# A change to a kernel

A Trainium2 kernel in raw Bass. Each change is traced through the code before it is run; then its result is given, and at the end why.

## The inputs

From the reference program:

~~~python
D_MODEL = 1024
BATCH = 1
SEQ = 2048
DEPTH = 1
DEC_BATCH = 1
DEC_SEQ = 32
PAST_LEN = 1024
CHUNK = 64
D_MIX = D_MODEL
ML_HEADS = 4
ML_DIM = 128
ML_WIDTH = ML_HEADS * ML_DIM
SB_HEADS = 8
SB_DIM = 64
SB_WIDTH = SB_HEADS * SB_DIM
Q_BLOCK = 128
D_FF = 2816
CONV_W = 3
EPS = 1e-6
SPLIT_SIZES = (ML_WIDTH, ML_WIDTH, ML_WIDTH, ML_WIDTH, ML_HEADS, ML_HEADS, SB_WIDTH, SB_WIDTH, SB_WIDTH)
D_IN = 4 * ML_WIDTH + 2 * ML_HEADS + 3 * SB_WIDTH
kernel_name = "hymba_mlstm_stickbreaking_convffn_step"
_drawn_inputs = setup_inputs
def setup_inputs(seed: int = 0) -> dict:
    key = jax.random.key(seed)
    ks = jax.random.split(key, 32)
    nrm = lambda k, shape: jax.random.normal(k, shape, jnp.float32)
    return {
        "x_prompt": nrm(ks[0], (BATCH, SEQ, D_MODEL)),
        "x_sample": nrm(ks[1], (DEC_BATCH, DEC_SEQ, D_MODEL)),
        "c_prompt": nrm(ks[2], (BATCH, D_MODEL)),
        "c_sample": nrm(ks[3], (DEC_BATCH, D_MODEL)),
        "state_mlstm_c": 0.1 * nrm(ks[4], (DEPTH, DEC_BATCH, ML_HEADS, ML_DIM, ML_DIM)),
        "state_mlstm_n": 0.5 * nrm(ks[5], (DEPTH, DEC_BATCH, ML_HEADS, ML_DIM)),
        "state_mlstm_m": 0.5 * nrm(ks[6], (DEPTH, DEC_BATCH, ML_HEADS)),
        "cache_sb_k": nrm(ks[7], (DEPTH, DEC_BATCH, PAST_LEN, SB_HEADS, SB_DIM)),
        "cache_sb_v": nrm(ks[8], (DEPTH, DEC_BATCH, PAST_LEN, SB_HEADS, SB_DIM)),
        "state_ffn_conv": nrm(ks[9], (DEPTH, DEC_BATCH, CONV_W - 1, 2 * D_FF)),
        "w_ada": 0.5 * D_MODEL ** -0.5 * nrm(ks[10], (DEPTH, D_MODEL, 6 * D_MODEL)),
        "b_ada": 0.01 * nrm(ks[11], (DEPTH, 6 * D_MODEL)),
        "norm1_w": 1.0 + 0.02 * nrm(ks[12], (DEPTH, D_MODEL)),
        "w_in": D_MODEL ** -0.5 * nrm(ks[13], (DEPTH, D_MODEL, D_IN)),
        "b_ig": 0.1 * nrm(ks[14], (DEPTH, ML_HEADS)),
        "b_fg": 3.0 + 0.5 * nrm(ks[15], (DEPTH, ML_HEADS)),
        "ml_norm_w": 1.0 + 0.02 * nrm(ks[16], (DEPTH, ML_HEADS, ML_DIM)),
        "sb_q_norm_w": 1.0 + 0.02 * nrm(ks[17], (DEPTH, SB_DIM)),
        "sb_k_norm_w": 1.0 + 0.02 * nrm(ks[18], (DEPTH, SB_DIM)),
        "sb_out_norm_w": 1.0 + 0.02 * nrm(ks[19], (DEPTH, SB_WIDTH)),
        "w_out": D_MIX ** -0.5 * nrm(ks[20], (DEPTH, D_MIX, D_MODEL)),
        "norm2_w": 1.0 + 0.02 * nrm(ks[21], (DEPTH, D_MODEL)),
        "w_up": D_MODEL ** -0.5 * nrm(ks[22], (DEPTH, D_MODEL, 2 * D_FF)),
        "w_conv": CONV_W ** -0.5 * nrm(ks[23], (DEPTH, CONV_W, 2 * D_FF)),
        "b_conv": 0.01 * nrm(ks[24], (DEPTH, 2 * D_FF)),
        "w_down": D_FF ** -0.5 * nrm(ks[25], (DEPTH, D_FF, D_MODEL)),
    }
def setup_inputs(seed=0):
    import zlib
    import numpy as np
    out = dict(_drawn_inputs(seed))
    spreads = {}
    factors = {'cache_sb_k': 4.362,
     'b_fg': 2.693,
     'ml_norm_w': 8.0,
     'sb_q_norm_w': 8.0,
     'sb_k_norm_w': 2.823,
     'sb_out_norm_w': 8.0,
     'norm2_w': 2.784,
     'b_conv': 8.0}
    for name, (base, spread) in spreads.items():
        noise = np.random.default_rng([zlib.crc32(name.encode()), seed]).standard_normal(out[name].shape)
        drawn = base * np.exp(spread * noise) if base else spread * noise
        out[name] = __import__('jax').numpy.asarray(drawn.astype(out[name].dtype))
    for name, factor in factors.items():
        out[name] = (out[name] * factor).astype(out[name].dtype)
    return out
~~~

## The kernel

This version passes the check below. Parts that the changes do not touch are left out, as marked.

~~~python
from contextlib import ExitStack
import itertools
import numpy as np
import concourse.bass as bass
from concourse import mybir
F32 = mybir.dt.float32
F32R = mybir.dt.float32r
ACT = mybir.ActivationFunctionType
ALU = mybir.AluOpType
AX = mybir.AxisListType
P = 128
D = 1024
KD = D // P
SEQ, DEC, PAST = 2048, 32, 1024
NPT = SEQ // P
NT = NPT + 1
TOK = NT * P
MH, MD = 4, 128
SH, SD = 8, 64
W5 = 512
# ... lines 21 to 25 left out
NMOD = 2 * KD
# ... lines 27 to 33 left out
def at_least(eng, sem, value):
    if not (isinstance(value, int) and value <= 0):
        eng.wait_ge(sem, value)
def tok(t):
    return bass.ds(t * P, P)
class Kernel:
# ... lines 40 to 42 left out
    def sem(self, name):
        self.nsem += 1
        self.own.append(self.nc.alloc_semaphore(f"{name}_{self.nsem}"))
        return self.own[-1]
# ... lines 47 to 50 left out
    def sems(self, *names):
        return [self.sem(n) for n in names]
# ... lines 53 to 55 left out
def sbuf(nc, ctx, name, shape, dt=F32):
    return ctx.enter_context(nc.sbuf_tensor(name, shape, dt))
def psum(nc, ctx, name, shape):
    return ctx.enter_context(nc.psum_tensor(name, shape, F32))
# ... lines 60 to 66 left out
def turns_of_four(eng, body):
    for t in range(4):
        body(Turn(t, t, 0))
    with eng.Fori(1, NPT // 4 - 1) as q:
        for j in range(4):
# ... lines 72 to 78 stand in the diff
    for dst, which, flip in ((K[:, b], 1, 0), (Q[:, b, 0], 0, 0), (Q[:, b, 1], 0, 1)):
        for half in range(2):
            yield dst[half * SD:(half + 1) * SD], d["qk_T"][which, half ^ flip, h, :, 0:SEQ]
def front(k, c, gc, dec, Q, K):
# ... lines 83 to 88 left out
    NR, NW, NS, NB, NX = 2, 12, 3, 4, 3
    AHEAD = NW - KD
    BY_ACT = 4
    HN = MH * NT
    last = NT - 1
    spans = [(n * W5, W5) for n in range(SEQ // W5)] + [(SEQ, P)]
    thirds = ((0, 172), (172, 342), (342, W5))
    c_in = k.sem("c_loaded")
# ... lines 97 to 103 stand in the diff
    raw_in = [k.sem(f"w_raw_loaded{n}") for n in range(NR)]
    w_low_dve = k.sem("w_low_by_dve")
    w_high, w_low, w_used, summed, taken = k.sems("w_high", "w_low", "w_used", "projected", "psum_taken")
    stored = [k.sem(f"proj_stored{n}") for n in range(NS)]
# ... lines 108 to 110 left out
    turn_stored = [k.sem("turn_stored0"), k.sem("turn_stored1")]
    sample_copied, sample_joined = k.sems("sample_copied", "sample_joined")
    first_in = k.sem("first_head_loaded")
    wg_high, wg_low, gates_summed, gates_taken, pad_stored = k.sems(
        "wg_high", "wg_low", "gates_summed", "gates_taken", "pad_stored")
    gates_stored = [k.sem(f"gates_stored{n}") for n in range(3)]
# ... lines 117 to 123 left out
    with ExitStack() as s:
        with ExitStack() as early:
            h_plain = [sbuf(nc, early, f"h1_plain{n}", [P, KD, TOK]) for n in range(2)]
# ... lines 127 to 153 stand in the diff
        block = s.enter_context(nc.Block())
        ada = h_plain[1][:, :, 0:4 * W5]
        bias, rows = h_plain[0][0:2, 0, 0:4 * W5], h_plain[0][0:2, 1, 0:4 * W5]
        x = lambda t: xs[:, t % NX]
        junk = xs[:, NX]
        xT = lambda t: R[:, 2 * (t % 2):2 * (t % 2) + 2].rearrange("p b n -> p (b n)")
        which = lambda t: slice(int(t == NPT), int(t == NPT) + 1)
        h_raw = lambda t: h_plain[1][:, :, tok(t)]
# ... lines 162 to 165 left out
        grow = lambda n: turnbuf[0:HN, n // 4, n % 4 * P:(n % 4 + 1) * P].bitcast(F32)
        IG, FG, AB, LF, B, RUN, M, U, G, W0, W1, W2 = (grow(n) for n in range(12))
        init, cut_b = ends[:, 0], ends[:, 1]
        end_a, end_b, end_m, before = (row[0:1, 0:HN].rearrange("o (h n) -> o h n", n=NT) for row in (FG, AB, LF, W1))
# ... lines 170 to 173 left out
        def weight(q, part):
            slot = q % NW
            return ring[:, slot, part] if slot < KD else late[:, slot - KD, part]
# ... lines 177 to 184 left out
        def _(sp):
            def load_x(t):
                at_least(sp, x_turned, t - NX + 1)
                sp.dma_start(x(t), d["x_all"][tok(t), :]).then_inc(x_in[t % NX], 16)
            def load_w(q):
                g, kk = divmod(q, KD)
                if q >= NR:
                    low_ready(sp, q - NR)
                sp.dma_start(raw[:, q % NR], d["w_in7"][ORDER[g], kk * P:(kk + 1) * P, :]).then_inc(raw_in[q % NR], 16)
            def store(n):
# ... lines 195 to 199 left out
                sp.dma_start(d["proj_out"][ORDER[g], tok(t), :], stage[:, n % NS]).then_inc(stored[n % NS], 16)
            def load_first_head():
# ... lines 202 to 205 left out
                for q in range(NQ - NR, NQ):
                    low_ready(sp, q)
                for n, (dst, src) in enumerate(head_parts(d, Q, K, 0)):
# ... lines 209 to 222 stand in the diff
                store(t)
                if t == last - 2:
                    for q in range(KD + NR, NW):
                        load_w(q)
            for q in range(NW, 2 * KD):
                load_w(q)
            for g in range(1, NG):
                for t in range(NT):
                    if t % 2 == 0 and t // 2 < AHEAD + NR and g + 1 < NG:
                        load_w((g + 1) * KD + t // 2)
                    if t == last and g + 1 < NG:
                        for kk in range(AHEAD + NR, KD):
                            load_w((g + 1) * KD + kk)
# ... lines 236 to 242 left out
        def _(act):
            copy = lambda to, at: nc.scalar.activation(to, at, ACT.Copy)
            def spread(t):
                act.wait_ge(x_in[t % NX], 16 * (t // NX) + 16)
                at_least(act, x_scaled, t - NX + 1)
                nc.scalar.activation(junk, x(t), ACT.Square, accum_out=st[:, t % NX, 0:1]).then_inc(squared, 1)
                act.wait_ge(squared, t + 1)
                nc.scalar.activation(st[:, t % NX, 1:2], st[:, t % NX, 0:1], ACT.Sqrt, bias=c["eps"][:],
                                     scale=1.0 / D).then_inc(std1_ready, 1)
            def split(q):
                act.wait_ge(raw_in[q % NR], 16 * (q // NR) + 16)
# ... lines 254 to 261 left out
                copy(weight(q, 0), raw[:, q % NR]).then_inc(w_high, 1)
            def shift(t):
# ... lines 264 to 271 left out
                copy(hH[:, :, tok(t)], h_raw(t)).then_inc(h_high, 1)
            def take(n):
# ... lines 274 to 284 left out
                copy(stage[:, n % NS], acc[:, n % NB]).then_inc(sample_copied, 1)
# ... lines 286 to 292 left out
            def take_turned(m):
# ... lines 294 to 297 left out
                copy(qH(m), pT).then_inc(turn_taken, 1)
# ... lines 299 to 312 left out
            act.dma_start(bias, d["b_ada"][:, 0:4 * W5].to_broadcast([2, 4 * W5])).then_inc(small_in, 16)
            act.dma_start(n1[:], d["norm1_T"]).then_inc(small_in, 16)
            act.dma_start(c["norm2"][:], d["norm2_T"]).then_inc(small_in, 16)
            act.dma_start(wg[:], d["w_gate"].rearrange("(k p) n -> p k n", p=P)).then_inc(small_in, 16)
# ... lines 317 to 331 stand in the diff
                        split(q)
                take(t)
                if t + 2 < NT:
                    shift(t + 2)
                if t + 4 < NT:
                    spread(t + 4)
            for q in range(NW, 2 * KD):
                split(q)
            for g in range(1, NG):
                for t in range(NT):
# ... lines 342 to 345 left out
                    if t == last and g + 1 < NG:
# ... lines 347 to 358 left out
        def _(dve):
            v = nc.vector
            def scale_rows(t):
                dve.wait_ge(std1_ready, t + 1)
                v.reciprocal(st[:, t % NX, 2:3], st[:, t % NX, 1:2]).then_inc(rstd1_ready, 1)
                dve.wait_ge(rstd1_ready, t + 1)
                v.tensor_scalar(x(t), x(t), st[:, t % NX, 2:3], None, ALU.mult).then_inc(x_scaled, 1)
# ... lines 366 to 371 left out
            def gate_log():
# ... lines 373 to 381 left out
                v.scalar_tensor_tensor(out=LF, in0=FG, scalar=0.0, in1=AB, op0=ALU.min, op1=ALU.subtract).then_inc(lf_ready, 1)
# ... lines 383 to 385 left out
            def gate_ends():
                dve.wait_ge(ends_turned, 1)
                v.tensor_copy(flat(end_a), R[0:1, 0, 0:HN]).then_inc(ends_taken, 1)
                v.tensor_copy(flat(end_b), R[0:1, 0, P:P + HN]).then_inc(ends_taken, 1)
# ... lines 390 to 403 left out
            def gate_rows():
                dve.wait_ge(before_turned, 1)
                v.tensor_copy(gcol[:, 0:1], R[0:HN, 1, 0:1]).then_inc(before_taken, 1)
                dve.wait_ge(before_taken, 1)
                v.scalar_tensor_tensor(out=M, in0=B, scalar=gcol[:, 0:1], in1=RUN, op0=ALU.add, op1=ALU.max).then_inc(m_ready, 1)
                v.tensor_tensor(G, IG, B, ALU.subtract).then_inc(u_ready, 1)
                dve.wait_ge(m_ready, 1)
                v.tensor_tensor(U, B, M, ALU.subtract).then_inc(u_ready, 1)
                dve.wait_ge(u_ready, 2)
                v.tensor_copy(gcol[:, 1:2], U[:, P - 1:P]).then_inc(dl_ready, 1)
            def gate_columns():
                dve.wait_ge(w_ready, 3)
                v.tensor_scalar(dd[:], c["ident"][0:HN, 0:HN], W0[:, P - 1:P], -1.0, ALU.mult, ALU.mult).then_inc(diag_ready, 1)
                dve.wait_ge(w_turned, 1)
                for q in range(3):
                    src = R[:, 2, q * P:q * P + HN].rearrange("p (h n) -> p n h", h=MH)
                    v.tensor_copy(gc[:, :, q, :], src).then_inc(cols_taken, 1)
                dve.wait_ge(dec_summed, 1)
                v.tensor_copy(dec[:], R[:, 3, 0:HN].rearrange("p (h n) -> p n h", h=MH)).then_inc(cols_taken, 1)
            def turned_low(m):
                dve.wait_ge(turn_taken, m + 1)
                at_least(dve, low_stored, 16 * m)
                v.tensor_tensor(qL, pT, qH(m).bitcast(F32), ALU.subtract).then_inc(turn_low, 1)
            def split_lows(g):
                for q in range((g + 1) * KD, (g + 2) * KD):
                    if by_dve(q):
                        dve.wait_ge(w_high, q + 1)
                        v.tensor_tensor(weight(q, 1), raw[:, q % NR], weight(q, 0).bitcast(F32), ALU.subtract).then_inc(w_low_dve, 1)
            def join_sample(g):
# ... lines 433 to 437 left out
                v.tensor_tensor(at, at, acc[DEC:2 * DEC, n % NB], ALU.add).then_inc(taken if ORDER[g] != 4 else sample_joined, 1)
            def norm(m):
                n = FIRST + m
                if n % NT == last:
                    join_sample(n // NT)
                part = stage[:, n % NS]
                heads = part.rearrange("p (h e) -> p h e", e=SD)
                dve.wait_ge(taken, n + 1)
                v.tensor_tensor(sq[:, m % 2], part, part, ALU.mult).then_inc(squares, 1)
                dve.wait_ge(squares, m + 1)
                v.tensor_reduce(nst[:, m % 2, 0], sq[:, m % 2].rearrange("p (h e) -> p h e", e=SD), AX.X,
                                ALU.add).then_inc(reduced, 1)
                dve.wait_ge(std_ready, m + 1)
                v.reciprocal(nst[:, m % 2, 2], nst[:, m % 2, 1]).then_inc(rstd_ready, 1)
                dve.wait_ge(rstd_ready, m + 1)
                v.tensor_tensor(heads, heads, nst[:, m % 2, 2].unsqueeze(2).to_broadcast([P, SH, SD]),
                                ALU.mult).then_inc(scaled, 1)
                dve.wait_ge(scaled, m + 1)
                g = m // NT
# ... lines 457 to 467 stand in the diff
                for e, (a, b) in enumerate(thirds):
                    at = slice(n * W5 + a, n * W5 + b)
                    op = v.tensor_tensor(rows[:, at], acc[32 * e:32 * e + 2, n, a:b], bias[:, at], ALU.add)
                op.then_inc(rows_ready, 1)
            dve.wait_ge(mod_turned, 1)
            v.tensor_copy(c["mod"][:, 0:NMOD], acc[:, 0, 0:2 * NMOD].rearrange("p (j c) -> p j c", c=2)).then_inc(mod_ready, 1)
            dve.wait_ge(mod_ready, 1)
            v.tensor_scalar(c["A1"][:], c["mod"][:, KD:2 * KD, :], 1.0, None, ALU.add).then_inc(lead, 1)
            dve.wait_ge(lead, 1)
            v.tensor_tensor(c["A1"][:], c["A1"][:], n1[:].unsqueeze(2).to_broadcast([P, KD, 2]), ALU.mult).then_inc(scale1, 1)
# ... lines 478 to 483 stand in the diff
                if t + 3 < NT:
                    scale_rows(t + 3)
            join_sample(0)
            for n, (a, w) in enumerate(spans):
# ... lines 488 to 510 left out
        def _(pool):
            g_ = nc.gpsimd
            def split_low(q):
                pool.wait_ge(w_high, q + 1)
                g_.tensor_tensor(weight(q, 1), raw[:, q % NR], weight(q, 0).bitcast(F32), ALU.subtract).then_inc(w_low, 1)
            def low(t):
                pool.wait_ge(h_high, t + 1)
                to = hL[:, :, tok(t)] if t < NPT else hH[:, :, SEQ + DEC:SEQ + 2 * DEC]
                own = tok(t) if t < NPT else slice(SEQ, SEQ + DEC)
                g_.tensor_tensor(to, h_plain[1][:, :, own], hH[:, :, own].bitcast(F32), ALU.subtract).then_inc(h_low, 1)
# ... lines 521 to 580 left out
            for g in range(1, NG):
                for t in range(NT):
# ... lines 583 to 589 left out
                    if t == last and g + 1 < NG:
# ... lines 591 to 598 left out
        def _(pe):
            mm_, turn_ = nc.tensor.matmul, nc.tensor.transpose
# ... lines 601 to 604 left out
                for kk in range(KD):
                    op = turn_(xT(t)[:, kk * P:(kk + 1) * P], x(t)[:, kk * P:(kk + 1) * P], c["ident"][:])
                op.then_inc(x_turned, 1)
# ... lines 608 to 615 stand in the diff
                    op.then_inc(mod_summed, 1)
                pe.wait_ge(rows_ready, 4)
                for j in range(NMOD):
                    op = turn_(acc[:, 0, 2 * j:2 * j + 2], rows[:, j * P:(j + 1) * P], c["ident"][0:2, 0:2])
                op.then_inc(mod_turned, 1)
            def project(n):
# ... lines 622 to 637 stand in the diff
                pe.wait_ge(wg_low, 1)
                pe.wait_ge(dve_part, NT)
                pe.wait_ge(act_part, NT)
                for n, (a, w) in enumerate(spans):
                    at_least(pe, gates_taken, 2 * n - 6)
                    w = min(w, SEQ + DEC - a)
                    low, at = (hL, a) if a < SEQ else (hH, a + DEC)
                    for kk in range(KD):
                        at_k = kk // 4 * 64 + kk % 4 * 8
                        both = wgHL[:].rearrange("p a b n -> p (a b n)")[:, at_k:at_k + 40]
                        mm_(R[0:40, n % 4, 0:w], both, hH[:, kk, a:a + w], start=(kk == 0), stop=False,
                            skip_group_check=True)
                        op = mm_(R[0:8, n % 4, 0:w], both[:, 0:8], low[:, kk, at:at + w], start=False, stop=(kk == KD - 1),
                                 skip_group_check=True)
                    op.then_inc(gates_summed, 1)
            def turn_ends():
                pe.wait_ge(run_ready, 2)
                turn_(R[0:1, 0, 0:HN], RUN[:, P - 1:P], c["ident"][0:HN, 0:HN])
                turn_(R[0:1, 0, P:P + HN], B[:, P - 1:P], c["ident"][0:HN, 0:HN]).then_inc(ends_turned, 1)
            def turn_before():
                pe.wait_ge(before_ready, 2)
                turn_(R[0:HN, 1, 0:1], flat(before), c["ident"][0:1, 0:1]).then_inc(before_turned, 1)
            def turn_weights():
# ... lines 661 to 665 left out
                mm_(R[:, 3, 0:HN], c["nones"][0:HN, :], dd[:], start=True, stop=True).then_inc(dec_summed, 1)
# ... lines 667 to 694 left out
def attention(k, c, Q, K, rows0, LG0, RU0):
    nc, d = k.nc, k.d
    W4, NPB1 = 4, NPB + 1
    PROMPT, SAMPLE, KEYS, QUERIES = range(4)
# ... lines 699 to 731 left out
    before = lambda h: sum(items[n][0] == SAMPLE or items[n][1] < h for n in scored if items[n][0] != SAMPLE or h > 3)
    NZ, NX, RB, RS, RA, RC, RO = 3, 2, 4, 8, 8, 4, 4
    qk_in = [k.sem("qk_loaded0"), k.sem("qk_loaded1")]
    rest_in = k.sem("later_keys_loaded")
    v_in = [k.sem("v_loaded0"), k.sem("v_loaded1")]
# ... lines 737 to 741 left out
    taken = [k.sem("turned_taken_by_act"), k.sem("turned_taken_by_dve")]
    stored = [k.sem(f"o_stored{n}") for n in range(RO)]
    rows0_set, rows0_in = k.sems("first_rows_set", "first_rows_loaded")
    with ExitStack() as s:
        S = sbuf(nc, s, "aS", [P, RS, W5])
        C = sbuf(nc, s, "aC", [P, RC, SEQ + 1])
        A = sbuf(nc, s, "aA", [P, RA, W5])
        of = sbuf(nc, s, "aof", [P, RO, 2 * SD])
        OT = sbuf(nc, s, "aOT", [P, 2, 2 * P])
        xq = sbuf(nc, s, "bxq", [P, W5])
        xk = sbuf(nc, s, "bxk", [P, NPB1, W5])
# ... lines 753 to 758 stand in the diff
        sbuf(nc, s, "ak_place", [P, 2 * SEQ])
        halves = sbuf(nc, s, "ahalves", [P, SD])
        far_s = sbuf(nc, s, "bfar", [P, 4, DEC], F32R)
        ofs = sbuf(nc, s, "bof", [P, 2, 4 * SD])
        Z = psum(nc, s, "a_z", [P, NZ, W5])
        X = psum(nc, s, "a_x", [P, NX, W5])
# ... lines 765 to 776 left out
        def last(n):
# ... lines 778 to 791 left out
        def part(ring, depth, n):
# ... lines 793 to 805 left out
        def _(sp):
            def load(h):
                if h == 0:
                    load_values(h)
                    rest = slice(2 * W5, SEQ)
                    for dst, src in itertools.islice(head_parts(d, Q, K, 0), 2):
                        sp.dma_start(dst[:, rest].bitcast(F32), src[:, rest]).then_inc(rest_in, 16)
                else:
                    at_least(sp, z_ready, before(h - 1))
                    for dst, src in head_parts(d, Q, K, h):
                        sp.dma_start(dst.bitcast(F32), src).then_inc(qk_in[h % 2], 16)
# ... lines 817 to 822 left out
            def load_sample():
                own = tok(NPT)
                sp.dma_start(xq[:], d["proj_out"][5, own, :]).then_inc(past_k_in, 16)
                for x, g, cache, sem in ((xk, 6, "past_k", past_k_in), (vs, 3, "past_v", past_v_in)):
                    sp.dma_start(x[:, 0:NPB], d[cache].rearrange("(b p) n -> p b n", p=P)).then_inc(sem, 16)
                    sp.dma_start(x[:, NPB], d["proj_out"][g, own, :]).then_inc(sem, 16)
                sp.wait_ge(sample_set, 3)
                sp.wait_ge(rows0_set, 2)
                for n in range(3):
                    sp.dma_start(rows0[:, n].rearrange("p h e -> p (h e)"), d["proj_out"][n, tok(0), :]).then_inc(rows0_in, 16)
                sp.dma_start(LG0[0:1], d["ug_d"][0:1, :, tok(0)]).then_inc(rows0_in, 16)
                sp.dma_start(RU0[1:2], d["ug_d"][1:2, :, tok(0)]).then_inc(rows0_in, 16)
                sp.dma_start(d["o_d"][SEQ + DEC:, :], ofs[0:P - DEC].rearrange("p h n -> p (h n)")).then_inc(sample_stored, 16)
            def store(n):
                kind, h, i, g = items[n]
                sp.wait_ge(o_taken, both(n) + 1)
                if kind == PROMPT:
                    p = prompt_duo(n) % RO
                    for e, row_ in enumerate(duos[h][names[both(n)][2]]):
                        sp.dma_start(d["o_d"][tok(row_), h * SD:(h + 1) * SD], of[:, p, e * SD:(e + 1) * SD]).then_inc(stored[p], 16)
# ... lines 843 to 858 left out
            for n in range(RO):
                sp.wait_ge(stored[n], 16 * SH * NPT // RO)
# ... lines 861 to 880 left out
        def _(act):
            def passing(n, m):
                act.wait_ge(z_ready, m + 1)
                at_least(act, left_ready, m - RB + 1)
                nc.scalar.activation(part(B, RB, n), part(Z, NZ, n), ACT.Sigmoid, scale=-1.0).then_inc(pass_ready, 1)
            def stopping(n, m):
                if m >= RS:
                    act.wait_ge(turned, scored[m - RS] + 1)
                nc.scalar.activation(part(S, RS, n), part(Z, NZ, n), ACT.Sigmoid).then_inc(stop_ready, 1)
# ... lines 890 to 949 left out
        def _(pool):
# ... lines 951 to 955 left out
            nc.gpsimd.memset(LG0[:], 1.0).then_inc(rows0_set, 1)
            nc.gpsimd.memset(RU0[:], 1.0).then_inc(rows0_set, 1)
# ... lines 958 to 964 left out
        def _(pe):
# ... lines 966 to 991 left out
            def turn(n):
                kind, a, i, g = items[n]
                if kind in (KEYS, QUERIES):
                    pe.wait_ge(past_k_in, 48)
                    src, parts = (xk[:, a] if kind == KEYS else xq), 4
                else:
                    pe.wait_ge(w_ready, rank[n] + 1)
                    src, parts = part(S, RS, n), len(blocks(n))
# ... lines 1000 to 1004 left out
            def av(n, m):
# ... lines 1006 to 1014 left out
                weight = part(A, RA, n)
# ... lines 1016 to 1030 left out
            def turn_out(n, m):
# ... lines 1032 to 1038 left out
                for e, row_ in enumerate(duos[h][names[both(n)][2]]):
                    used = slice(0, SD if row_ == 0 else P)
                    mm = nc.tensor.matmul(O[:, both(n) % 2, 2 * P + e * SD:2 * P + (e + 1) * SD], OT[used, p % 2, e * P:(e + 1) * P],
                                          halves[used], start=True, stop=True, skip_group_check=True)
                mm.then_inc(out_turned, 1)
            for n in steps:
                every(turn, n - 3)
                scores(turn_out, n - 8)
                scores(z, n + 4)
                scores(batch, n - 6)
def mlstm_output_ffn(k, c, gc, dec, rows0, LG0, RU0, upL, o3, res2, y2):
    nc, d = k.nc, k.d
    MA = MD + 1
    qkv_in = [k.sem("qkv_loaded0"), k.sem("qkv_loaded1")]
    ug_in = [k.sem("ug_loaded0"), k.sem("ug_loaded1")]
    stored = [k.sem("h_stored0"), k.sem("h_stored1")]
    (ones_ready, state_in, k_scaled, q_weighted, v_ready, vw_ready, turned, q_taken, k_taken, qw_taken, d_ready, s_ready,
# ... lines 1056 to 1061 left out
    w_in = [k.sem("w_ada_loaded0"), k.sem("w_ada_loaded1")]
    wo_in = [k.sem("w_out_loaded0"), k.sem("w_out_loaded1")]
# ... lines 1064 to 1068 left out
    y_in = [k.sem(f"tile_loaded{n}") for n in range(4)]
    res_in = [k.sem("residual_loaded0"), k.sem("residual_loaded1")]
    x1_stored = [k.sem("x1_stored0"), k.sem("x1_stored1")]
    h2_stored = [k.sem("h2_stored0"), k.sem("h2_stored1")]
# ... lines 1073 to 1079 left out
    NV = 5
# ... lines 1081 to 1091 left out
    NR = 8
# ... lines 1093 to 1096 left out
    raw_in = [k.sem("w_up_loaded0"), k.sem("w_up_loaded1")]
    h_in = [k.sem(f"h2_loaded{n}") for n in range(NV)]
    row_in = [k.sem(f"w_down_loaded{n}") for n in range(NR)]
    act_in = [k.sem(f"act_loaded{n}") for n in range(3)]
    x_in = [k.sem("x1_loaded0"), k.sem("x1_loaded1")]
    y_stored = [k.sem("y_stored0"), k.sem("y_stored1")]
    second_low = [k.sem("second_w_low_even"), k.sem("second_w_low_odd")]
# ... lines 1104 to 1108 left out
    groups_in = [k.sem(f"w_down_group_loaded{n}") for n in range(5)]
# ... lines 1110 to 1114 left out
    with ExitStack() as s:
# ... lines 1116 to 1118 left out
        with ExitStack() as over:
            xT = psum(nc, over, "exT", [P, D])
            yT = psum(nc, over, "eyT", [P, D])
            acc = psum(nc, over, "eacc", [P, 2, D])
# ... lines 1123 to 1155 left out
        o_at = lambda j: o3[:] if j == 3 else o[:, j]
# ... lines 1157 to 1160 left out
        with ExitStack() as over:
# ... lines 1162 to 1165 left out
        with ExitStack() as over:
            yH = sbuf(nc, over, "eyH", [P, 2, KD, P], F32R)
            yL = sbuf(nc, over, "eyL", [P, 2, KD, P], F32R)
            gate = sbuf(nc, over, "egate", [P, 2, D])
            mix = sbuf(nc, over, "emix", [P, 2, D])
            res = sbuf(nc, over, "ex", [P, 2, D])
            xn = sbuf(nc, over, "exn", [P, 2, D])
            h2 = sbuf(nc, over, "eh2", [P, 2, KD, P])
            h[0] = sbuf(nc, over, "fh0", [P, 2, KD, WT], F32R)
            raw = sbuf(nc, over, "fraw", [P, 2, KD, P])
            upH = sbuf(nc, over, "fwH", [P, 2, KD, P], F32R)
        with ExitStack() as over:
            sbuf(nc, over, "fskip5", [P, LATER])
            freed[0] = sbuf(nc, over, "dfreed0", [P, RANGE], F32R)
            rows18 = sbuf(nc, over, "drows18", [P, 2, 2, W5], F32R)
            down_gate = sbuf(nc, over, "dgate", [P, 2, D])
        with ExitStack() as over:
            sbuf(nc, over, "fskip6", [P, LATER])
            freed_plain[0] = sbuf(nc, over, "dfreed_plain0", [P, RANGE])
            rows18_plain = sbuf(nc, over, "drows18_plain", [P, 2, 2, W5])
        wa = sbuf(nc, s, "mwa", [P, 2, KD, 2 * P])
        mod_rows = sbuf(nc, s, "mmod_rows", [2, NM * P])
        x = [rows0, sbuf(nc, s, "mx1", [P, 3, MH, MD])]
        LG = [LG0, sbuf(nc, s, "mLG1", [2, MH, P])]
        RU = [RU0, sbuf(nc, s, "mRU1", [2, MH, P])]
        ks = sbuf(nc, s, "mks", [P, 2, MH, MD])
# ... lines 1192 to 1194 left out
        T = sbuf(nc, s, "mT", [P, 2, 3, MH, P])
# ... lines 1196 to 1223 left out
        hH = [h[w][:, 0] for w in range(NV)]
        hL = [h[w][:, 1] for w in range(NV)]
# ... lines 1226 to 1255 left out
        def cols(n):
# ... lines 1257 to 1259 left out
        def _(sp):
            def load(i):
                at_least(sp, y_turned, i.t - 3)
                sp.dma_start(y[:, i.j, 0:W5], d["h_d"][tok(i.t), :]).then_inc(y_in[i.j], 16)
                sp.dma_start(y[:, i.j, W5:], d["o_d"][tok(i.t), :]).then_inc(y_in[i.j], 16)
                sp.dma_start(o_at(i.j), d["proj_out"][4, tok(i.t), :]).then_inc(y_in[i.j], 16)
            def residual(i):
                at_least(sp, x1_ready, i.t - 1)
                sp.dma_start(res[:, i.u], d["x_all"][tok(i.t), :]).then_inc(res_in[i.u], 16)
# ... lines 1269 to 1293 left out
            def store_tiles(a, b, sem):
                sp.dma_start(d["act_d"][a:b, :, LAST, :].rearrange("t p e -> p t e"),
                             V[:, 0, a * P:b * P].rearrange("p (t e) -> p t e", e=P)).then_inc(sem, 16)
# ... lines 1297 to 1300 left out
            def second_row(kk):
                if kk >= NR:
                    sp.wait_ge(second_low[kk % 2], (kk - NR) // 2 + 1)
                sp.dma_start(ring[kk % NR], d["w_down"][kk * P:(kk + 1) * P, W5:]).then_inc(row_in[kk % NR], 16)
# ... lines 1305 to 1307 left out
            def load_x(n):
                at_least(sp, out_ready, n - 1)
                sp.dma_start(res2[:, n % 2], d["x1_d"][tok(n % NT), cols(n)]).then_inc(x_in[n % 2], 16)
            def load_h(w):
                for u in range(2):
                    sp.wait_ge(h2_stored[u], 16 * len(range(u, covered(w), 2)))
                sp.dma_start(hL[w].bitcast(F32), d["h2_d"][:, :, window(w)]).then_inc(h_in[w], 16)
            sp.dma_start(C[1][:], d["c_init"]).then_inc(state_in, 16)
            sp.dma_start(mod_rows[:], d["b_ada"][:, NMOD * P:].to_broadcast([2, NM * P])).then_inc(bias_in, 16)
            def body(t, u, r, first):
# ... lines 1318 to 1321 left out
                for n in range(3):
                    sp.dma_start(x[u][:, n].rearrange("p h e -> p (h e)"), d["proj_out"][n, tok(t), :]).then_inc(qkv_in[u], 16)
                sp.wait_ge(ones_ready, 2)
                sp.dma_start(LG[u][0:1], d["ug_d"][0:1, :, tok(t)]).then_inc(ug_in[u], 16)
                sp.dma_start(RU[u][1:2], d["ug_d"][1:2, :, tok(t)]).then_inc(ug_in[u], 16)
# ... lines 1327 to 1352 left out
            for n in range(2):
                src = d["mods"][n:n + 1, (2 * KD - NMOD) * P:(3 * KD - NMOD) * P]
                sp.dma_start(gate[:, n], src.to_broadcast([P, D])).then_inc(gate_in, 16)
# ... lines 1356 to 1393 left out
            for n in range(2):
                src = d["mods"][n:n + 1, (5 * KD - NMOD) * P:(6 * KD - NMOD) * P]
                sp.dma_start(down_gate[:, n], src.to_broadcast([P, D])).then_inc(down_gate_in, 16)
# ... lines 1397 to 1419 left out
        def _(pool):
            def pair(i, after):
                for j in range(2):
                    pool.wait_ge(w_high, 2 * i + j + 1)
                    at_least(pool, up_done, after[j])
                    nc.gpsimd.tensor_tensor(upL[:, j], raw[:, j], upH[:, j].bitcast(F32), ALU.subtract).then_inc(w_low, 1)
            def store_y(n):
                w, b = act_of(n)[1], n % 2
                pool.wait_ge(out_ready, n + 1)
                pool.dma_start(d["y_out"][tok(n % NT), cols(n)], y2[:, b]).then_inc(y_stored[b], 16)
# ... lines 1430 to 1473 left out
        def _(act):
            def spread(i):
                act.wait_ge(y_in[i.j], 48 * i.q + 48)
                at_least(act, rstd_ready, i.t - 3)
                for h in range(MH + 1):
                    span = slice(h * MD, (h + 1) * MD) if h < MH else slice(W5, D)
                    op = nc.scalar.activation(sq[:, span], y[:, i.j, span], ACT.Square, accum_out=st[:, i.j, 0, h:h + 1])
                op.then_inc(summed, 1)
                act.wait_ge(summed, i.t + 1)
                nc.scalar.activation(st[:, i.j, 2, 0:MH], st[:, i.j, 0, 0:MH], ACT.Sqrt, bias=c["eps"][:], scale=1.0 / MD)
                nc.scalar.activation(st[:, i.j, 2, MH:MH + 1], st[:, i.j, 0, MH:MH + 1], ACT.Sqrt, bias=c["eps"][:],
                                     scale=1.0 / W5).then_inc(std_ready, 1)
# ... lines 1486 to 1496 left out
            def scale_rows(i):
                act.wait_ge(inverse_ready, i.t + 1)
                at_least(act, x1_turned, i.t - 1)
                nc.scalar.activation(xn[:, i.u], mix[:, i.u], ACT.Copy, scale=xst[:, i.u, 2:3]).then_inc(x1_scaled, 1)
# ... lines 1501 to 1633 left out
        def _(dve):
# ... lines 1635 to 1879 left out
            for n in range(ND):
# ... lines 1881 to 1887 left out
                if n == SWITCH - 2:
                    for kk in range(1, NF, 2):
                        dve.wait_ge(second_high, kk + 1)
                        hi, lo = row(kk)
                        v.tensor_tensor(lo, ring[kk % NR], hi.bitcast(F32), ALU.subtract).then_inc(second_low[1], 1)
# ... lines 1893 to 1895 left out
        def _(pe):
# ... lines 1897 to 1904 left out
            def tile_slot(i):
# ... lines 1906 to 1912 left out
                passes = ((yH, wH), (yH, wL)) if sample(i) else ((yH, wH), (yL, wH), (yH, wL))
                for half in range(2):
                    cols = slice(half * W5, (half + 1) * W5)
# ... lines 1916 to 1946 left out
            def down(n):
# ... lines 1948 to 1950 left out
                for kk in range(NF):
# ... lines 1952 to 1959 left out
                    passes = ((0, hi), (0, lo)) if t == NPT else ((0, hi), (1, hi), (0, lo))
# ... lines 1961 to 2001 left out
            def numerator(chunk):
                t, u, r = chunk
                last = isinstance(t, int) and t == NPT
# ... lines 2005 to 2049 left out
            for q, (w, j) in enumerate(by_range()):
                pe.wait_ge(h_low, w + 1)
# ... lines 2052 to 2076 left out
def build(nc, dram):
    with ExitStack() as ctx:
# ... lines 2079 to 2084 left out
        k.scratch("x1_d", [TOK, D])
        k.scratch("h2_d", [P, KD, TOK])
        k.scratch("act_d", [NT, P, NF, P])
        k.scratch("gates_d", [8, TOK])
# ... lines 2089 to 2094 left out
        gc = sbuf(nc, ctx, "gate_cols", [P, NT, 3, MH])
        dec = sbuf(nc, ctx, "decay", [P, NT, MH])
        with ExitStack() as over:
            sbuf(nc, over, "under", [P, UNDER])
            Q = sbuf(nc, over, "aq", [P, 2, 2, SEQ], F32R)
            sbuf(nc, over, "between", [P, BETWEEN])
            K = sbuf(nc, over, "ak", [P, 2, SEQ], F32R)
        front(k, c, gc, dec, Q, K)
        k.end_phase()
        with ExitStack() as over:
            upL = sbuf(nc, over, "fwL", [P, 2, KD, P], F32R)
            o3 = sbuf(nc, over, "eo3", [P, W5])
        with ExitStack() as over:
            res2 = sbuf(nc, over, "dx", [P, 2, W5])
            y2 = sbuf(nc, over, "dy", [P, 2, W5])
        rows0 = sbuf(nc, ctx, "mx0", [P, 3, MH, MD])
        LG0 = sbuf(nc, ctx, "mLG0", [2, MH, P])
        RU0 = sbuf(nc, ctx, "mRU0", [2, MH, P])
        attention(k, c, Q, K, rows0, LG0, RU0)
        k.end_phase()
        mlstm_output_ffn(k, c, gc, dec, rows0, LG0, RU0, upL, o3, res2, y2)
        k.end_phase()
OUTS = {
    "y_out": [TOK, D],
    "conv_out": [2, 4 * NF, P],
    "m_out": [2, MH, 1],
    "c_out": [2, P, MH, MD + 1],
    "proj_out": [7, TOK, W5],
}
def layout(i):
# ... lines 2125 to 2127 left out
    cols = lambda a, n: f(np.asarray(a).reshape(n, P).T)
# ... lines 2129 to 2180 left out
~~~

## The check

Each version is built for the chip and then run in the instruction-level simulator with its race detector on. The run must end, and the outputs must be finite and agree with the reference within bounds. A version can fail by a data race, a semaphore race, a deadlock, NaN or inf, wrong values, a read of memory that it has not written, or a refusal by the build. The simulator fills memory that was never written with NaN and refuses most reads of bytes that still belong to an earlier tile.

## Change 1, to the kernel above

~~~diff
--- before.py
+++ after.py
@@ -72,7 +72,7 @@
             body(Turn(4 * q + j, j, q))
     for t in range(NPT - 4, NT):
         body(Turn(t, t % 4, t // 4))
-UNDER = 2 * KD * TOK + 4
+UNDER = 2 * KD * TOK + P
 BETWEEN = KD * W5
 def head_parts(d, Q, K, h):
     b = h % 2
@@ -97,7 +97,7 @@
     small_in, zero, sig_ready, silu_ready, mod_summed, rows_ready, mod_turned, mod_ready, lead, scale1 = k.sems(
         "small_loaded", "constants_set", "sigmoid_ready", "silu_ready", "mod_summed", "mod_rows_ready", "mod_turned",
         "mod_ready", "scale_plus_one", "scale_ready")
-    ada_in = [k.sem(f"w_ada_loaded{n}") for n in range(4)]
+    ada_in = [k.sem(f"w_ada_loaded{n}") for n in range(16)]
     x_in = [k.sem(f"x_loaded{n}") for n in range(NX)]
     squared, std1_ready, rstd1_ready, x_scaled, x_turned, act_part, dve_part, h_high, h_low = k.sems(
         "x_squared", "x_std", "x_rstd", "x_scaled", "x_turned", "h_act_part", "h_dve_part", "h_high", "h_low")
@@ -127,27 +127,29 @@
             xs = sbuf(nc, early, "px", [P, NX + 1, D])
         hH = sbuf(nc, s, "h1H", [P, KD, TOK], F32R)
         hL = sbuf(nc, s, "h1L", [P, KD, TOK], F32R)
-        sbuf(nc, s, "pspare", [P, 4])
+        sbuf(nc, s, "pspare", [P, P])
         late = sbuf(nc, s, "plate", [P, NW - KD, 2, W5], F32R)
         ring = sbuf(nc, s, "pring", [P, KD, 2, W5], F32R)
         raw = sbuf(nc, s, "praw", [P, NR, W5])
         stage = sbuf(nc, s, "pstage", [P, NS, W5])
         turnbuf = sbuf(nc, s, "pturn", [P, 3, W5], F32R)
-        nst = sbuf(nc, s, "pnst", [P, 2, 3, SH])
         nw = sbuf(nc, s, "pnw", [P, 2, SD])
         st = sbuf(nc, s, "pst", [P, NX, 3])
-        cT = sbuf(nc, s, "pcT", [P, KD, 2])
-        sg = sbuf(nc, s, "psg", [P, KD, 2])
         n1 = sbuf(nc, s, "pn1", [P, KD])
         wg = sbuf(nc, s, "pwg", [P, KD, 8])
         wgHL = sbuf(nc, s, "pwgHL", [P, 2, 2, 4 * 8], F32R)
         gb = sbuf(nc, s, "pgb", [HN, 2])
         gcol = sbuf(nc, s, "pgcol", [HN, 2])
         ones = sbuf(nc, s, "pones", [HN, P])
-        dd = sbuf(nc, s, "pdd", [HN, HN])
         ends = sbuf(nc, s, "pends", [1, 2, MH, NT])
         m0 = sbuf(nc, s, "pm0", [1, MH])
         m_end = sbuf(nc, s, "pm_end", [1, 2, MH])
+        with ExitStack() as over:
+            cT = sbuf(nc, over, "pcT", [P, KD, 2])
+            sg = sbuf(nc, over, "psg", [P, KD, 2])
+        nst = sbuf(nc, s, "pnst", [P, 2, 3, SH])
+        with ExitStack() as over:
+            dd = sbuf(nc, over, "pdd", [HN, HN])
         pad = sbuf(nc, s, "ppad", [8, P - DEC])
         acc = psum(nc, s, "pacc", [P, NB, W5])
         R = psum(nc, s, "pR", [P, 4, W5])
@@ -209,14 +211,19 @@
                     at = slice(0, 2 * W5 if n < 2 else SEQ)
                     sp.dma_start(dst[:, at].bitcast(F32), src[:, at]).then_inc(first_in, 16)
             sp.dma_start(cT[:], d["c_T"]).then_inc(c_in, 16)
-            for t in range(NX):
+            for t in range(NX - 1):
                 load_x(t)
             src = d["w_ada"].rearrange("(k p) n -> p k n", p=P)
-            first_weights = ((0, 1), (), (2, 3), range(4, KD + NR))
             for n in range(4):
-                sp.dma_start(ada[:, :, n * W5:(n + 1) * W5], src[:, :, n * W5:(n + 1) * W5]).then_inc(ada_in[n], 16)
-                for q in first_weights[n]:
-                    load_w(q)
+                cols = slice(n * W5, (n + 1) * W5)
+                for e in range(4):
+                    two = slice(2 * e, 2 * e + 2)
+                    sp.dma_start(ada[:, two, cols], src[:, two, cols]).then_inc(ada_in[4 * n + e], 16)
+                load_w(2 * n)
+                load_w(2 * n + 1)
+            load_x(NX - 1)
+            for q in range(KD, KD + NR):
+                load_w(q)
             for t in range(NT):
                 if t + NX < NT:
                     load_x(t + NX)
@@ -317,15 +324,16 @@
             act.wait_ge(c_in, 16)
             nc.scalar.activation(sg[:], cT[:], ACT.Sigmoid).then_inc(sig_ready, 1)
             act.wait_ge(zero, 9)
-            for t in range(NX):
+            for t in range(NX - 1):
                 spread(t)
-            act.wait_ge(small_in, 64)
-            copy(wgHL[:, :, 0], wg[:].rearrange("p (a k) n -> p a (k n)", a=2)).then_inc(wg_high, 1)
             for q in range(KD):
                 split(q)
             for t in range(2):
                 shift(t)
-            spread(NX)
+            for t in range(NX - 1, NX + 1):
+                spread(t)
+            act.wait_ge(small_in, 64)
+            copy(wgHL[:, :, 0], wg[:].rearrange("p (a k) n -> p a (k n)", a=2)).then_inc(wg_high, 1)
             for t in range(NT):
                 if t == last - 1:
                     for q in range(KD, NW):
@@ -457,11 +465,8 @@
                 v.tensor_tensor(heads, heads, nw[:, g:g + 1, :].to_broadcast([P, SH, SD]), ALU.mult).then_inc(weighted, 1)
             dve.wait_ge(sig_ready, 1)
             v.tensor_tensor(c["silu_c"][:], cT[:], sg[:], ALU.mult).then_inc(silu_ready, 1)
-            for t in range(NX):
+            for t in range(NX - 1):
                 scale_rows(t)
-            dve.wait_ge(wg_high, 1)
-            v.tensor_tensor(wgHL[:, :, 1], wg[:].rearrange("p (a k) n -> p a (k n)", a=2), wgHL[:, :, 0].bitcast(F32),
-                            ALU.subtract).then_inc(wg_low, 1)
             dve.wait_ge(small_in, 64)
             for n in range(4):
                 dve.wait_ge(mod_summed, n + 1)
@@ -478,6 +483,10 @@
             dve.wait_ge(scale1, 1)
             for t in range(2):
                 shift(t)
+            scale_rows(NX - 1)
+            dve.wait_ge(wg_high, 1)
+            v.tensor_tensor(wgHL[:, :, 1], wg[:].rearrange("p (a k) n -> p a (k n)", a=2), wgHL[:, :, 0].bitcast(F32),
+                            ALU.subtract).then_inc(wg_low, 1)
             for t in range(NT):
                 if t + 2 < NT:
                     shift(t + 2)
@@ -608,8 +617,9 @@
             def modulate():
                 pe.wait_ge(silu_ready, 1)
                 for n in range(4):
-                    pe.wait_ge(ada_in[n], 16)
                     for kk in range(KD):
+                        if kk % 2 == 0:
+                            pe.wait_ge(ada_in[4 * n + kk // 2], 16)
                         for e, (a, b) in enumerate(thirds):
                             op = mm_(acc[32 * e:32 * e + 2, n, a:b], c["silu_c"][:, kk, :], ada[:, kk, n * W5 + a:n * W5 + b],
                                      start=(kk == 0), stop=(kk == KD - 1))
@@ -622,16 +632,19 @@
                 g, t = divmod(n, NT)
                 at_least(pe, taken, n - NB + 1)
                 if g == 0:
-                    pe.wait_ge(h_low, t + 1)
+                    pe.wait_ge(*((h_high, 1) if t == 0 else (h_low, t + 1)))
                 passes = ((hH, 0), (hL, 0), (hH, 1)) if t < NPT else ((hH, 0), (hH, 1))
-                for kk in range(KD):
+                order = [(kk, *p) for kk in range(KD) for p in passes]
+                if n == 0:
+                    order = [p for p in order if p[1] is hH] + [p for p in order if p[1] is hL]
+                for j, (kk, h, w) in enumerate(order):
                     q = g * KD + kk
-                    if t == 0:
+                    if t == 0 and w == 0 and h is hH:
                         low_ready(pe, q)
-                    for part, (h, w) in enumerate(passes):
-                        op = mm_(acc[:, n % NB], h[:, kk, tok(t)], weight(q, w), start=(kk == 0 and part == 0),
-                                 stop=(kk == KD - 1 and part == len(passes) - 1))
-                    if t == last and kk < KD - 1:
+                    if n == 0 and h is hL and kk == 0:
+                        pe.wait_ge(h_low, 1)
+                    op = mm_(acc[:, n % NB], h[:, kk, tok(t)], weight(q, w), start=(j == 0), stop=(j == len(order) - 1))
+                    if t == last and kk < KD - 1 and w == 1:
                         op.then_inc(w_used, 1)
                 op.then_inc(summed, 1)
             def gates():
@@ -753,6 +766,7 @@
         qs = sbuf(nc, s, "bq", [P, SH // 2, P])
         ks = sbuf(nc, s, "bk", [P, SH // 2, NPB1 * P])
         vs = sbuf(nc, s, "bv", [P, NPB1, W5])
+        sbuf(nc, s, "apad", [P, P - 4])
         sbuf(nc, s, "aq_place", [P, 4 * SEQ])
         V = sbuf(nc, s, "av", [P, 2, NPT, SD])
         B = sbuf(nc, s, "aB", [P, RB, W5])
~~~

### Trace

1. The hunks in order.
 - `UNDER` grows from `2*KD*TOK+4` to `+P`, which moves Q and K by 124 floats.
 - `ada_in` goes from 4 to 16 semaphores.
 - `pspare` grows from 4 to 128 floats. `nst` and `dd` move; `cT`/`sg` and `nst`, and `dd` and `pad`, come to share addresses.
 - SP: two x tiles first, 16 ada pieces with two w loads per n, then `load_x(2)`, then w 8 and 9.
 - ACT: spreads 0..1, split 0..7, shift 0..1, spread 2..3, then the `wg` copy.
 - DVE: `scale_rows(0..1)` early; `scale_rows(2)` and the `wg` low part after `shift(0..1)`.
 - PE: `modulate` waits per piece; `project` reorders tile 0.
 - attention: `apad` of 124 floats.

2. Placement. The nested `ExitStack` frees its tensors on exit, so the next allocation takes the same bytes. `cT` and `sg` are 16 floats each, 128 bytes. `nst` is 2*3*8=48 floats, 192 bytes, and so covers both. `dd` is [68, 68], 272 bytes; `pad` [8, 96], 384 bytes, covers it.

3. Does `nst` overwrite `cT`/`sg` while they are live? Their last reader is DVE `tensor_tensor(c["silu_c"][:], cT[:], sg[:], ...)`, which increments `silu_ready`. The first writer of `nst` is DVE `tensor_reduce(nst[:, m % 2, 0], ...)` in `norm`, after `taken >= n+1` for n >= FIRST. `taken` follows `summed`, which follows PE matmuls issued after `modulate`, which waits `silu_ready`. ACT's Sqrt into `nst[...,1]` follows `reduced`. The chain orders it.

4. Does `pad` collide with `dd`? `dd` is written by DVE in `gate_columns` after `w_ready >= 3` and read by PE's `mm_(R[:, 3, 0:HN], c["nones"][0:HN, :], dd[:], ...)`. `pad` is [8, 96]; the name `pad_stored` suggests it is set to constants and stored to DRAM as padding of the gates (`gates_d` is [8, TOK], and the sample tile has 32 real columns and 96 padded). Its memset and store lines are left out. `act.wait_ge(zero, 9)` counts nine increments of `zero`, so the one that sets `pad` may be among them, at the start. The store would then have to finish before `dd` is written. `gate_log` reads rows that are loaded back from `gates_d`, including the padded columns of the sample tile, and `dd` follows those rows through `w_ready`. If the load waits `pad_stored`, the overlap is ordered by data. The wait itself is not printed; the data dependence, padded columns stored before the gate rows are loaded, supports it.

5. Widths. `pspare`=128 floats per partition, `UNDER`=2*KD*TOK+128: hH and hL are 2*KD*TOK, then pspare, then `late`, so Q starts where `late` starts. `late` is 4*2*512=4096 floats = `BETWEEN` = KD*W5 = 4096? Q is 2*2*2048=8192. K begins at UNDER+8192+4096=UNDER+12288. `late`+`ring` = 4096+8192 = 12288, so K starts at `raw`. The equality that placed them at +4 holds at +128. Q covers `late` and the first half of `ring`, as before. Attention: `vs` then `apad` of 124 floats, then `aq_place`; +124 matches 128-4.

6. Space in front: growth 124*4=496 bytes, less 128 and 272 by sharing, so +96 bytes. The largest printed buffers: hH+hL 139264, pspare 512, late 16384, ring 32768, raw 4096, stage 6144, turnbuf 6144. That is 205312. Then nw 512, st 36, n1 32, wg 256, wgHL 512, gb 8, gcol 8, ones 512, ends 2*4*17*4=544, m0 16, m_end 32, nst 192, pad 384: 3044, giving 208356. `gate_cols` 17*3*4*4=816, `decay` 272: 209444. The limit is about 208 KiB, about 212,800, leaving about 3,400 for constants `c`: ident 512, nones 512, mod, A1, silu_c 64 and others of lines left out. `mod` for 48 columns by 2 is 384. These sum to about 1.5 KB. The total fits on printed lines, with hidden ones unknown; the change adds 96. In attention 496 bytes are added, with a total that cannot be formed; `aq_place` must meet Q, so the pad was sized to address.

7. SP order. The old weights came (0,1), (), (2,3), 4..9. New: `load_w(2n)`, `load_w(2n+1)` after pieces of n. `load_w(q)` for q>=2 calls `low_ready(sp, q-2)`, which needs the low half of q-2. For n=1, `load_w(2)` waits on the low part of 0: needs `w_high` 1 from ACT `split(0)`. ACT reaches `split(0)` after `spread(0)`, `spread(1)`; both need x tiles 0 and 1, loaded first. `spread(t)` waits `x_scaled` only for t-2, so none. Was `w_low` dependent on a Pool or DVE? `by_dve(q)` decides; `split_lows(g)` handles (g+1)*KD onward, so no q below 8, leaving q<8 to Pool. Pool's opening lines are left out.

8. Could SP's later ada pieces be stuck? `split(0)` requires only raw_in[0]. Pool `split_low(0)` requires `w_high` 1. Pool's `low(t)` lines come with h_high; the split lows of 0..7 must precede `low(0)`, as ACT splits 0..7 precede `shift(0)`. SP's `load_w(7)` needs low of 5. No dependence on modulation. SP then `load_x(2)`: `at_least(sp, x_turned, 0)` passes. `load_w(8)` needs low 6 and `load_w(9)` low 7. No cycle.

9. Does `split(q)` write ring slots 0..7 while something else is in them? `h_plain[0..1]` and `xs` are early: h_plain is 2*69632=139264, equal to hH+hL. `xs` is 4*1024*4=16384 bytes, beginning at 139264, covering pspare (512) and `late` up to 139264+16384=155648. `late` begins at 139776 and ends at 156160. With pspare at 128 floats, ring begins at 156160, past xs. Splits 0..7 touch only `ring`. Splits 8..11 go to `late`, at t == last-1, after the x tiles. Safe.

10. ACT/DVE/PE round trip. ACT: spread 0,1; split 0..7; `shift(0)`, which waits `mod`/`A1` chain and turned x; then spread(2), spread(3). DVE: scale_rows 0,1; then `small_in 64`, modulation rows, shift 0,1, `scale_rows(2)`, then `wg_high`. `shift(0)` needs x_turned 1 from PE. PE's order of `turn_x` around `modulate` lies in left-out lines 667-694. If PE turned x tiles 0..2 before or just after `modulate`, with the third before DVE's `mod_turned`, then x_scaled 3 would be needed while DVE waits on `mod_summed`.

11. PE's main sequence is not printed, and the diff leaves it unchanged. The xT uses R banks 2*(t%2), so two slots: `turn_x(2)` must wait until shift(0) has taken slot 0. `turn_x(2)` before `modulate` would have deadlocked in the passing code too, since shift(0) follows `scale1`. So at most turn 0 and 1 precede `modulate`, and these need only x_scaled 1, 2. The new order satisfies that.

12. `spread(3)` waits `x_scaled >= 1` and `x_in[0] >= 32`; SP `load_x(3)` waits `x_turned >= 1`. SP reaches it after `load_w(9)`. Satisfied. `spread(3)` writes `st[:,0]`, whose reader was scale 0: ordered by x_scaled. In `spread`, `junk` is written by ACT alone. In the loop, ACT `spread(t+4)` and DVE `scale_rows(t+3)` start at 4 and 3: counts are continuous.

13. `wg` ordering: ACT copies after spread(3), which needs nothing from `wg_high`. DVE `scale_rows(2)` needs std 3 from spread(2), which follows ACT `shift(1)`; no dependency on DVE beyond shift(1). `gates` on PE waits `wg_low` late. `copy` now waits `small_in 64`; DVE still has its own such wait. Pieces of `wgHL` partition by the third index, so no new overlap.

14. PE `modulate`: `ada_in[4n + kk//2]` pieces cover kk 2e, 2e+1. Correct. `ada` is in h_plain[1], and `h_raw(t)` writes there only after mod.

15. PE `project(0)`: `order` is 16 hH products, then 8 hL. The wait `pe.wait_ge(h_high, 1)` for t=0: does `h_high` mean the whole of hH tile 0? ACT's `copy(hH[:, :, tok(t)], h_raw(t))` covers all kk. hH lies on h_plain[0], where `bias`/`rows` sit; these were read by `mod_turned`. `low_ready(q)` is taken at (hH, 0), and that implies the high part since low reads it. At t=0 for g>0 first order item is hH,0: satisfied. `h_low` wait before the first hL read; Pool's `low(0)` needs h_high only. Start at j==0 and stop at j==23 hold. For n>0, the order per kk is unchanged.

16. `w_used` at t == last: passes (hH,0),(hH,1), `w == 1` is the last of each kk. Same count, and n=16 is not n=0. With `kk<7` unchanged. At n=0, the acc bank 0 is written while `acc[:,0,0:2*NMOD]` was read by DVE before `mod_ready`; h_high 1 follows `A1` and so is later. Also banks 1..3 held `rows` inputs, read before `mod_turned`. Closed. hL on h_plain[1]: Pool's `to = hL[:,:,tok(0)]` reads and overwrites the same bytes elementwise; unaffected.

17. Weighing: the riskiest new access is `pad` over `dd`, ordered through padded gate columns on unseen lines; next the `low_ready` meeting order in SP, closed by step 8. The printed lines show no fault, and the pairs of address changes match. The forecast is a pass, with the residual on `pad`'s hidden lines and on space.

Verdict before the run: it passes the check (chance of passing: 77 in 100).

### Result

The version failed with a data race.

~~~text
RaceCondition: Single-core race (core 0)
WRITE(aB) without proper synchronization with prior op READ(ak) which is PE instruction #3287, but this WRITE is only synchronized with PE instructions through #3283.
Prior Instruction I-11715 :  PE Matmult wait:S[stop_ready_114]>=3 out=[dt.float32@a_z_set+1024:[[1536, 128], [1, 512]]] in=[dt.float32r@ak_set:[[4096, 128], [1, 512]], dt.float32r@aq_set+512:[[8192, 128], [1, 128]]] start_tensor_calc=True stop_tensor_calc=False tile_size=(128, 128) tile_position=(0, 0) 
Current Instruction I-6410 : ACT Activation wait:S[z_ready_112]>=4 out=[dt.float32@aB_set+1536:[[2048, 128], [1, 512]]] in=[dt.float32@a_z_set:[[1536, 128], [1, 512]], 0, -1, 0] func=ActivationFunctionType.Sigmoid  update:S[pass_ready_113]++1
~~~

## Trying a fix

The message says the ACT Sigmoid writing slot 3 of aB (aB_set+1536) is not ordered after PE instruction #3287, which reads ak from its start. So B runs into K. Sizes: rows0 through `vs` is 34820 floats, 139280 bytes; with `C`'s 32784 bytes rounded to a 32-byte granule (32 is inferred), it takes 139296. `apad` of 124 floats is 496 bytes, rounded to 512, so `aq_place` starts at 139808. `UNDER` of 34944 floats puts Q at 139776. V and B fill `BETWEEN`, so B ends 32 bytes inside K. The changed line `sbuf(nc, s, "apad", [P, P - 4])` sets this off. With `UNDER` as it is, `apad` has to take up 480 bytes after rounding; 120 floats do. `pspare` and `UNDER` are whole granules and already agree, so only `apad` changes.

~~~diff
--- before.py
+++ after.py
@@ -767,5 +767,5 @@
         ks = sbuf(nc, s, "bk", [P, SH // 2, NPB1 * P])
         vs = sbuf(nc, s, "bv", [P, NPB1, W5])
-        sbuf(nc, s, "apad", [P, P - 4])
+        sbuf(nc, s, "apad", [P, P - 8])
         sbuf(nc, s, "aq_place", [P, 4 * SEQ])
         V = sbuf(nc, s, "av", [P, 2, NPT, SD])
~~~

With 480 bytes, `aq_place` starts at 139296+480=139776, Q's own start, and B ends exactly where K begins. Attention shrinks by 32 bytes, so space is no new risk, and no semaphore count moves. The residual risk is a granule larger than 32 bytes, which would leave the overlap, or a later fault that this race hid. The reported instructions lie in attention, so the reordered front had probably run already. Chance of passing: 90 in 100.

The patched version passed the check.

The run confirms that four floats fewer in `apad` end the race and that no later fault was hidden behind it; the patched version was not run on a chip. The patch cures the fault by separating the bytes, adds no order and gives up no part of the change. The 32-byte granule was inferred; the pass fits it and rules out 64, which would have left an overlap. By the same sums, `P + 4` in both `pspare` and `UNDER` with `apad` at `P` would also make the addresses meet. That variant was not run, and it takes 32 more bytes in the front, where the full total rests on left-out lines.

## Why change 1 failed

Tensors that share bytes must be ordered, which is the message's own rule; nothing orders the reported aB write against the `ak` read of PE instruction #3287, so their addresses must keep them apart. In the starting kernel they did: `UNDER`, 34820 floats, and the attention prefix both rounded to 34824. A chip would be harmed: the sigmoid row overwrites keys 0 to 7, which later `scores(z, ...)` products of head 0 read.

The trace in hindsight. Step 5 went wrong on attention: "+124 matches 128-4". It compared increments of raw floats and assumed that the allocator packs without rounding. It never summed the attention tensors, although step 6 notes that "`aq_place` must meet Q" and then says "the pad was sized to address".

The printed code gives the warning. In the tensors up to `vs` in attention and up to `pspare` in front, the only odd sizes are C, `[P, RC, SEQ + 1]`, and the old `pspare`, `[P, 4]`, both ending 16 bytes past a multiple of 32. The change takes the odd tail out of one path and leaves it in the other.

Step 6 says of attention "a total that cannot be formed"; the prefix up to `vs` can be. Its growth of 96 bytes also ignores rounding. Step 4 leaned on left-out lines for `pad` and `dd`; the message does not name that overlap, and the patched version passes with it untouched. Step 17 repeats the false step in "the pairs of address changes match": K moves by 120 floats and aB by 128. Its ranking missed the placeholder alignment.

To carry over. When a change moves a tensor that a later phase re-reserves by placeholders, sum both prefixes in bytes with the allocator's rounding; equal increments in floats do not prove equal addresses.
